# A change to a kernel

A Trainium2 kernel in raw Bass. Each change is traced through the code before it is run; then its result is given, and at the end why.

## The inputs

From the reference program:

~~~python
D_MODEL = 1024
BATCH = 1
SEQ = 512
DEPTH = 2
N_MIXERS = 2
N_LAYERS_A = (DEPTH + 1) // 2
N_LAYERS_B = DEPTH // 2
MLA_HEADS = 8
QK_NOPE = 128
QK_ROPE = 64
V_DIM = 128
Q_LORA = 384
KV_LORA = 256
ROPE_THETA = 10000.0
SWA_HEADS = 16
SWA_KV_HEADS = 4
SWA_HEAD_DIM = 64
WINDOW = 128
D_FF = 4 * D_MODEL
BLOCK_Q = 128
EPS = 1e-6
DEPTH_2 = 1
HEAD_DIM = 64
HEADS_PER_GROUP = 4
DILATED_GROUPS = ((128, 1), (512, 4), (2048, 16))
N_GROUPS = len(DILATED_GROUPS)
N_ATTN_HEADS = N_GROUPS * HEADS_PER_GROUP
ATTN_WIDTH = N_ATTN_HEADS * HEAD_DIM
ATTN_OUT_WIDTH = HEADS_PER_GROUP * HEAD_DIM
ROT_DIM = HEAD_DIM // 4
ROPE_THETA_2 = 500000.0
BLOCK = 128
POOL_WINDOWS = (2, 4, 8, 16)
POOL_GROUP_WIDTH = 128
POOL_WIDTH = len(POOL_WINDOWS) * POOL_GROUP_WIDTH
N_BRANCHES = 2
IN_WIDTH = 3 * ATTN_WIDTH + POOL_WIDTH + N_BRANCHES * D_MODEL
D_FF_2 = 2816
RMS_EPS = 1e-6
_drawn_inputs = setup_inputs
def setup_inputs(seed=0):
    out = dict(first_inputs(seed))
    for name, value in second_inputs(seed + 1).items():
        if name != "x":
            out[name + "_2"] = value
    return out
def setup_inputs(seed=0):
    import zlib
    import numpy as np
    out = dict(_drawn_inputs(seed))
    spreads = {}
    factors = {'g_mix': 5.706,
     'mla_g_q': 8.0,
     'mla_g_kv': 8.0,
     'swa_b_qkv': 8.0,
     'swa_sinks': 15.22,
     'swa_b_o': 8.0,
     'ffn1_norm_2': 6.457,
     'mix_norm_2': 6.213,
     'pool_scale_2': 18.306,
     'ffn2_norm_2': 25.495,
     'final_norm_2': 7.423}
    for name, (base, spread) in spreads.items():
        noise = np.random.default_rng([zlib.crc32(name.encode()), seed]).standard_normal(out[name].shape)
        drawn = base * np.exp(spread * noise) if base else spread * noise
        out[name] = __import__('jax').numpy.asarray(drawn.astype(out[name].dtype))
    for name, factor in factors.items():
        out[name] = (out[name] * factor).astype(out[name].dtype)
    return out
~~~

## The kernel

This version passes the check below. Parts that the changes do not touch are left out, as marked.

~~~python
import concourse.bass as bass
from concourse import mybir
from contextlib import ExitStack
S = 512
D = 1024
F32 = mybir.dt.float32
F32R = mybir.dt.float32r
I32 = mybir.dt.int32
ALU = mybir.AluOpType
ACT = mybir.ActivationFunctionType
AX = mybir.AxisListType
EPS = 1e-6
# ... lines 13 to 16 left out
FULL = slice(0, 512)
HALF = (slice(0, 256), slice(256, 512))
def flat(w):
    if w is None:
# ... lines 21 to 24 left out
class Queues:
# ... lines 26 to 28 left out
    def _add(self, eng, sem, by, fn, waits):
        tok = None
        if sem is not None:
# ... lines 32 to 35 left out
    def act(self, fn, *waits):
        return self._add("act", "act", 1, fn, waits)
    def dve(self, fn, *waits):
        return self._add("dve", "dve", 1, fn, waits)
    def pe(self, fn, *waits, sig=False):
        return self._add("pe", "pe" if sig else None, 1, fn, waits)
# ... lines 42 to 47 left out
    def play(self, eng, engine, sems):
        seen = {}
        for waits, fn, sem, by in self.q[eng]:
# ... lines 51 to 55 left out
            if sem is not None:
                ins.then_inc(sems[sem], by)
class Ring:
    def __init__(self, n):
        self.ids, self.at, self.rel, self.busy = list(range(n)), 0, [None] * n, set()
# ... lines 61 to 64 left out
    def take(self):
        for _ in self.ids:
            i = self.next()
            self.at += 1
            if i not in self.busy:
                return i
        assert False, "no slot is free"
def bass_two_blocks(nc, A, out):
# ... lines 73 to 75 left out
    with ctx:
        base = -(-nc.sbuf_base // 64) * 64
        at = [base]
        def place(nbytes):
            o = at[0]
            at[0] += nbytes
            return o
        names = [0]
        def sb(shape, dt, offset):
            names[0] += 1
            return nc.alloc_sbuf_tensor_at(f"t{names[0]}", shape, dt, offset=offset)
        o_raw = place(NRAW * 8 * KB)
        o_hi = place(NW * 8 * KB)
        o_lo = place(NW * 8 * KB)
        o_x = place(16 * KB)
        o_h = place(32 * KB)
        AR = place(66 * KB + 512)
        o_tmp = place(NTMP * 2 * KB)
        o_r = place(2 * KB)
        o_ssq = place(2 * KB)
        o_acc = place(4 * KB)
        o_c = place(4 * 512)
# ... lines 98 to 104 stand in the diff
        WLO = [sb([128, 2048], F32R, o_lo + i * 8 * KB) for i in range(NW)]
        X = sb([128, 8, S], F32, o_x)
        HHI = sb([128, 8, S], F32R, o_h)
        HLO = sb([128, 8, S], F32R, o_h + 16 * KB)
        TMP = [sb([128, S], F32, o_tmp + i * 2 * KB) for i in range(NTMP)]
        TMPR = [sb([128, S], F32R, o_tmp + i * 2 * KB) for i in range(NTMP)]
        RT = sb([128, S], F32, o_r)
        SSQ = sb([128, S], F32, o_ssq)
        ACC = sb([128, D], F32, o_acc)
        ACCR = sb([128, D], F32R, o_acc)
        CONST = sb([128, 3, 128], F32, o_c)
        ident, causal, rot = CONST[:, 0, :], CONST[:, 1, :], CONST[:, 2, :]
        ONESR = sb([128, 128], F32R, o_c + 3 * 512)
        ones = ONESR[:, :].bitcast(F32)
        VEC = sb([128, 116], F32, o_v)
# ... lines 120 to 125 stand in the diff
        XIN = sb([128, 4, D], F32, AR)
        V1 = sb([115, 128], F32, AR + 16 * KB)
        V2 = sb([96, 128], F32, AR + 17 * KB)
        V0 = sb([8, 128], F32, AR + 18 * KB)
        SC = sb([128, 8], F32, AR + 19 * KB)
        CC = sb([128, 8], F32, AR + 19 * KB + 64)
        POS = sb([128, S], I32, AR + 20 * KB)
        PA = sb([128, S], F32, AR + 22 * KB)
# ... lines 134 to 139 left out
        t_const = dma("const", CONST[:, 0:3, :], A["k_const"])
# ... lines 141 to 143 left out
        for name, ap, k in (
# ... lines 145 to 153 left out
            ("final_norm", A["final_norm_2"].rearrange("(j p) -> j p", p=128), 8),
# ... lines 155 to 172 left out
        def col(name, j=0, k=1):
            return VEC[:, rows[name] + j:rows[name] + j + k]
        invf = VEC[:, 115:116]
        SILUC = sb([128, 8], F32, o_st + 64 * 4)
        SUMS = sb([128, 8], F32, o_st + 72 * 4)
        b = banks.take()
        t = pe(lambda e, b=b: e.transpose(PS[:, b, 0:8], V0[:, :], ident[0:8, 0:8]), t_c, t_const, sig=True)
        t_e = act(lambda e, b=b: e.activation(SC[:, :], PS[:, b, 0:8], ACT.Exp, scale=-1.0), t)
        t = dve(lambda e: e.tensor_scalar(CC[:, :], SC[:, :], 1.0, None, ALU.add), t_e)
        t = dve(lambda e: e.reciprocal(SC[:, :], CC[:, :]), t)
        t_silu = dve(lambda e, b=b: e.tensor_tensor(SILUC[:, :], PS[:, b, 0:8], SC[:, :], ALU.mult), t)
        banks.rel[b] = [t_e, t_silu]
        t = dve(lambda e: e.memset(TMP[0][:, 0:128], 1.0))
        t_ones = dve(lambda e: e.tensor_copy(ONESR[:, :], TMP[0][:, 0:128]), t)
        tmps.rel[0] = t_ones
# ... lines 188 to 196 left out
        def weight(name, ap, kt, ncol, parts=None):
            plan.append(dict(kind="w", name=name, ap=ap, kt=kt, nc=ncol, parts=parts))
        def ada(l, v, kind="a"):
            w = A["w_ada"][l].rearrange("(k p) n -> p k n", p=128)
            for u in range(4):
                plan.append(dict(kind=kind, l=l, v=v, u=u, kt=2, nc=D,
                                 ap=w[:, 2 * u:2 * u + 2, v * D:(v + 1) * D]))
        def load():
# ... lines 205 to 210 left out
            ap, dst = it["ap"], it["rawv"]
# ... lines 212 to 216 left out
        def take_tmp():
            for _ in range(NTMP):
                i = tmps.take()
                if tmps.rel[i] != "held":
                    break
            rel, tmps.rel[i] = tmps.rel[i], "held"
            assert rel != "held"
            return i, TMP[i], rel
        def begin_mod(l, v, t_acc):
            held = []
            for hf in range(2):
                cs = slice(512 * hf, 512 * hf + 512)
                i, _, rel = take_tmp()
                th = act(lambda e, i=i, cs=cs: e.activation(TMPR[i][:, :], ACC[:, cs], ACT.Copy), t_acc, rel)
                tl = dve(lambda e, i=i, cs=cs: e.tensor_tensor(ACCR[:, cs], ACC[:, cs], TMPR[i][:, :].bitcast(F32),
# ... lines 232 to 234 left out
        def end_mod(l, v, held):
            dst = MOD[:, l, v * 8:v * 8 + 8]
            freed = []
            for hf, (i, cs, th, tl) in enumerate(held):
# ... lines 239 to 241 left out
                t = pe(lambda e, b=b, cs=cs: e.matmul(PS[:, b, :], ONESR[:, :], ACCR[:, cs], start=False, stop=True),
                       tl, sig=True)
# ... lines 244 to 261 left out
        def turn_row(l, v, t_row):
# ... lines 263 to 274 left out
            dst = MOD[:, l, v * 8:v * 8 + 8]
# ... lines 276 to 281 left out
        def split(later=False):
# ... lines 283 to 316 left out
            else:
                i = w_ring.take()
                it["slot"] = i
                width = it.get("wide", it["nc"])
# ... lines 321 to 478 left out
        for _ in range(NRAW):
# ... lines 480 to 488 left out
        def hs(cs):
            return [i for i in range(2) if cs == FULL or cs == HALF[i]]
        def mm3(o, wh, wl, xh, xl, first, last, waits, sig):
            pe(lambda e: e.matmul(o, wh, xh, start=first, stop=False), waits)
            pe(lambda e: e.matmul(o, wh, xl, start=False, stop=False))
            return pe(lambda e: e.matmul(o, wl, xh, start=False, stop=last), sig=sig)
        def linear(name, nunits, outs, xs, evac, swap=False, halves=False, mid=None, frees_h=False, first=None):
            its = []
            parts = HALF if halves else (FULL,)
            for hf, cs in enumerate(parts):
                tiles = [n for n in range(len(outs)) if not (swap and halves) or n // 2 == hf]
                bk = {}
                for n in tiles:
                    bk[n] = banks.take()
                    banks.busy.add(bk[n])
                k0 = 0
                for u in range(nunits):
                    if hf == 0:
                        its.append(use(name, 1 if first and u == 0 else 9))
                        if first and u == 0:
                            first()
# ... lines 510 to 512 left out
                    for n in tiles:
                        c, w = outs[n]
                        o = PS[:, bk[n], 0:w] if swap else PS[:, bk[n], cs]
                        for k in range(it["kt"]):
                            xh, xl, tx = xs(k0 + k, n, cs)
                            wh, wl = it["hi"][:, k, c:c + w], it["lo"][:, k, c:c + w]
                            end = k == it["kt"] - 1
                            waits = [it["ready"], tx, banks.rel[bk[n]] if u == 0 and k == 0 else None]
                            sig = end and (last_unit or n == tiles[-1])
                            first, last = u == 0 and k == 0, last_unit and end
                            if swap:
                                t = mm3(o, xh, xl, wh, wl, first, last, waits, sig)
                            else:
                                t = mm3(o, wh, wl, xh, xl, first, last, waits, sig)
# ... lines 527 to 534 stand in the diff
                        if last_unit and n == tiles[-1] and frees_h:
                            for i in hs(cs):
                                h_rel[i] = t
                    k0 += it["kt"]
                    if hf == len(parts) - 1:
                        done(it, t)
        x_tok = [[None, None] for _ in range(8)]
        h_tok = [[None, None] for _ in range(8)]
        h_rel = [None, None]
        ssq_rel, ssq_t = [None, None], [None, None]
        ssq2_rel, ssq2_t = [None, None], [None, None]
        r_rel = [None, None]
        SSQ2 = sb([128, S], F32, AR + 64 * KB)
        def x_at(j, cs):
            return [x_tok[j][i] for i in hs(cs)]
# ... lines 550 to 556 stand in the diff
                          [rel_t[i] for i in hs(cs)])
                for i in hs(cs):
                    acc_t[i] = new
                return
            i, tm, rel = take_tmp()
            ts = act(lambda e: e.activation(tm[:, cs], src, ACT.Square, scale=scale), t, rel)
            def add():
                new = on(lambda e: e.tensor_tensor(acc[:, cs], acc[:, cs], tm[:, cs], ALU.add), ts,
                          [acc_t[f] for f in hs(cs)])
# ... lines 566 to 591 stand in the diff
                    i, tm, free = take_tmp()
                    t = dve(lambda e, j=j, tm=tm: e.scalar_tensor_tensor(tm[:, cs], X[:, j, cs], gain(j), R[:, cs],
                                                                         ALU.mult, ALU.mult), free, t_r, x_at(j, cs),
                            t_mod)
                    if shift is None:
                        th = act(lambda e, j=j, tm=tm: e.activation(HHI[:, j, cs], tm[:, cs], ACT.Copy), t, after)
                    else:
                        th = act(lambda e, j=j, tm=tm: e.activation(HHI[:, j, cs], tm[:, cs], ACT.Identity,
                                                                    bias=shift(j)), t, after, t_mod)
                    held[j] = (i, tm, t, th)
                    for i in hs(cs):
                        rel[i] = t
                if j > chunks.start:
                    p = j - 1
                    i, tm, t, th = held.pop(p)
                    if shift is None:
                        tl = (pool if p % 2 else dve)(lambda e, p=p, tm=tm: e.tensor_tensor(HLO[:, p, cs], tm[:, cs],
                                                                       HHI[:, p, cs].bitcast(F32), ALU.subtract),
                                 t, th, after)
                    else:
                        tl = dve(lambda e, p=p, tm=tm: e.scalar_tensor_tensor(HLO[:, p, cs], tm[:, cs], shift(p),
                                                                              HHI[:, p, cs].bitcast(F32), ALU.add,
                                                                              ALU.subtract), t, th, after)
                    tmps.rel[i] = [th, tl]
                    for i in hs(cs):
                        h_tok[p][i] = [th, tl]
        def modulation(l, v):
            while not ((l, v) in mod_tok and (l, v + 1) in mod_tok):
                if late:
                    late.pop(0)[1]()
                else:
# ... lines 623 to 644 stand in the diff
            ts = slice(n * 128, n * 128 + 128)
            return HHI[:, k, ts], HLO[:, k, ts], h_tok[k][n // 2]
        def two_parts(hi, lo, src, t, *after):
            th = act(lambda e: e.activation(hi, src, ACT.Copy), t, after)
            tl = dve(lambda e: e.tensor_tensor(lo, src, hi.bitcast(F32), ALU.subtract), t, th, after)
            return [th, tl]
        def add_x(j, o, scale, t, t_scale, cs, stats=True):
            t = dve(lambda e: e.scalar_tensor_tensor(X[:, j, cs], o, scale, X[:, j, cs], ALU.mult, ALU.add),
                    t, x_at(j, cs), t_scale)
            for i in hs(cs):
                x_tok[j][i] = t
            add_up()
# ... lines 657 to 661 left out
        def closing(norm):
            return dict(halves=True, mid={(1, 0, 1): lambda: norm(0)})
        def opening(norm, at=2):
            return dict(halves=True, first=lambda: norm(2), mid={(0, 0, at): lambda: norm(1)})
        def rotated(o, t, cosv, sinv, rotm, t_tab, then, cs=FULL):
            i, tm, rel = take_tmp()
            ta = act(lambda e: e.activation(tm[:, cs], o, ACT.Copy), t, rel)
            def turn():
                b2 = banks.take()
                banks.busy.add(b2)
                tp = pe(lambda e: e.matmul(PS[:, b2, cs], rotm, tm[:, cs], start=True, stop=True), ta, banks.rel[b2],
                        t_tab, sig=True)
                t1 = pool(lambda e: e.tensor_tensor(tm[:, cs], tm[:, cs], cosv, ALU.mult), ta, tp, t_tab)
                t2 = dve(lambda e: e.tensor_tensor(PS[:, b2, cs], PS[:, b2, cs], sinv, ALU.mult), tp, t_tab)
                def finish():
                    t3 = dve(lambda e: e.tensor_tensor(tm[:, cs], tm[:, cs], PS[:, b2, cs], ALU.add), t1, t2)
                    banks.busy.discard(b2)
                    banks.rel[b2] = t3
                    tmps.rel[i] = then(tm[:, cs], t3, cs)
# ... lines 681 to 683 left out
        def stacked(dst, src, e_half, t, *after):
            a, b = slice(64 * e_half, 64 * e_half + 64), slice(64 - 64 * e_half, 128 - 64 * e_half)
            th = act(lambda e: e.activation(dst[a, :], src[a, :], ACT.Copy), t, after)
            tl = dve(lambda e: e.tensor_tensor(dst[b, :], src[a, :], dst[a, :].bitcast(F32), ALU.subtract), t, th,
                     after)
            return [th, tl]
        def doubled(hi, lo, src, e_half, t, *after, both=True):
            a = slice(64 * e_half, 64 * e_half + 64)
            b = slice(64 - 64 * e_half, 128 - 64 * e_half)
            th = act(lambda e: e.activation(hi[a, :], src[a, :], ACT.Copy), t, after)
            out = [th, act(lambda e: e.activation(hi[b, :], src[a, :], ACT.Copy), t, after)]
            for rows in (a, b)[:1 + both]:
                out.append(dve(lambda e, rows=rows: e.tensor_tensor(lo[rows, :], src[a, :], hi[a, :].bitcast(F32),
                                                                    ALU.subtract), t, th, after))
            return out
        def masked_max(P, src, mask, st, t, *waits, first=-3.0e38):
            return dve(lambda e: e.tensor_tensor_reduce(out=P, in0=src, in1=mask, scale=1.0, scalar=first, op0=ALU.add,
                                                        op1=ALU.max, accum_out=st), t, waits)
        for j in range(8):
            b = banks.take()
            for t4 in range(4):
                t = pe(lambda e, j=j, b=b, t4=t4: e.transpose(PS[:, b, t4 * 128:(t4 + 1) * 128],
                                                              XIN[:, t4, j * 128:(j + 1) * 128], ident),
                       t_x, t_const, banks.rel[b] if t4 == 0 else None, sig=(t4 == 3))
            t = act(lambda e, j=j, b=b: e.activation(X[:, j, :], PS[:, b, :], ACT.Copy), t)
            banks.rel[b] = t
            x_tok[j] = [t, t]
            add_up()
            sumsq(j, X[:, j, :], t, on=pool)
            if j % 2:
                split()
        b = banks.take()
        pe(lambda e, b=b: e.transpose(PS[:, b, 0:115], V1[:, :], ident[0:115, 0:115]), t_vec, t_const, banks.rel[b])
        t = pe(lambda e, b=b: e.transpose(PS[:, b, 128:224], V2[:, :], ident[0:96, 0:96]), sig=True)
        t_cols.append(dve(lambda e, b=b: e.tensor_copy(VEC[:, 0:115], PS[:, b, 0:115]), t))
        t_cols.append(dve(lambda e, b=b: e.tensor_copy(MOD[:, :, :].rearrange("p l v -> p (l v)"), PS[:, b, 128:224]), t))
        banks.rel[b] = t_cols[1]
# ... lines 721 to 727 stand in the diff
        C3 = TWO_PI - C1 - C2
        MAGIC = 12582912.0
        t_tab, t_arena = [], []
        def rope_angles():
            t = pool(lambda e: e.tensor_copy(PA[:, :], POS[:, :]), t_vec)
            t_ang = pool(lambda e: e.tensor_scalar(PB[:, :], PA[:, :], invf, None, ALU.mult), t)
            for dst, quarter in ((SIN, 0.0), (COS, 0.25)):
                t = pool(lambda e, quarter=quarter: e.tensor_scalar(PA[:, :], PB[:, :], 1.0 / TWO_PI, quarter, ALU.mult,
                                                                    ALU.add), t_ang)
                t = pool(lambda e: e.tensor_scalar(PC[:, :], PA[:, :], MAGIC, None, ALU.add), t)
                t = pool(lambda e: e.tensor_scalar(PA[:, :], PC[:, :], MAGIC, None, ALU.subtract), t)
                t_n, cur = t, PB
                for c, out in ((C1, PD), (C2, dst), (C3, PD)):
                    t = pool(lambda e, c=c: e.tensor_scalar(PC[:, :], PA[:, :], -c, None, ALU.mult), t)
                    t = pool(lambda e, out=out, cur=cur: e.tensor_tensor(out[:, :], PC[:, :], cur[:, :], ALU.add), t)
                    cur = out
                t = pool(lambda e, quarter=quarter: e.tensor_scalar(PC[:, :], PD[:, :], quarter * TWO_PI, 3.1415925,
                                                                    ALU.add, ALU.min), t)
                t = pool(lambda e, dst=dst: e.tensor_scalar(dst[:, :], PC[:, :], -3.1415925, None, ALU.max), t)
                t_tab.append(t)
        def rope_end():
            angles = list(t_tab)
            t_tab[:] = [act(lambda e, T=T: e.activation(T[:, :], T[:, :], ACT.Sin), angles) for T in (SIN, COS)]
            t_arena.extend(now("pe", "dve", "act", "pool"))
        rope_angles()
        split()
        split()
# ... lines 755 to 761 stand in the diff
        QRS = sb([128, 4, S], F32R, AR + 32 * KB)
        CQH = sb([128, 3, S], F32R, AR + 40 * KB)
        CQL = sb([128, 3, S], F32R, AR + 46 * KB)
        CKH = sb([128, 2, S], F32R, AR + 52 * KB)
        CKL = sb([128, 2, S], F32R, AR + 56 * KB)
        PBUF = [sb([128, 1280], F32, AR + c * KB) for c in (52, 57, 40, 45)]
        PSLOT = [0, 1, 0, 1, 2, 3, 0, 1]
        PT5 = [sb([128, 256], F32, AR + (50 + i) * KB) for i in range(2)]
# ... lines 770 to 772 left out
        def low_rank(n, gain, hi, lo, width, toks):
            held = []
            def evac(m, o, t, cs):
                if cs != HALF[1]:
                    held.append([*take_tmp(), []])
                i, tm, rel, ts = held[m]
                t = act(lambda e: e.activation(tm[:, cs], o, ACT.Copy), t, rel)
                ts.append(t)
# ... lines 781 to 797 stand in the diff
        ck_evac, ck_scale, ck_norm = low_rank(2, lambda j: col("g_kv", j), CKH, CKL, 256, ck_tok)
        linear("dq", 2, list(three), hx, cq_evac, halves=True, mid={(1, 0, 0): rope_end, (1, 0, 2): lambda: cq_scale(0)})
        def kr_then(tm, t, cs):
            kr_tok.extend(two_parts(KRH[:, cs], KRL[:, cs], tm, t, ssq_rel, r_rel))
            return list(kr_tok)
        kr_later = []
        def dkv_evac(n, o, t, cs):
            if n < 2:
                return ck_evac(n, o, t, cs)
            add_up()
            ta = rotated(o, t, COS[:, cs], SIN[:, cs], rot, t_tab, kr_then, cs)
            kr_later.append(later.pop())
# ... lines 810 to 838 left out
        for hb in range(2):
            it = use("ukv")
            for hh in range(4):
                h = 4 * hb + hh
                b = banks.take()
# ... lines 844 to 851 left out
            for t4 in range(4):
                b = banks.take()
                ts = slice(t4 * 128, t4 * 128 + 128)
                o = PS[:, b, :].rearrange("p (h c) -> p h c", c=128)
                for k in range(2):
                    t = mm3(o, CKH[:, k, ts], CKL[:, k, ts], vh[:, k, :, 128:256], vl[:, k, :, 128:256],
                            k == 0, k == 1, [banks.rel[b] if k == 0 else None], k == 1)
                tv = act(lambda e, hb=hb, t4=t4, o=o: e.activation(VV[:, 4 * hb:4 * hb + 4, t4, :], o, ACT.Copy), t,
                         t_arena)
                banks.rel[b] = tv
                vv_tok[(hb, t4)] = tv
            done(it, t)
        MSCALE = 192.0 ** -0.5
        SPOS = {3: (0, 0, 512), 2: (1, 0, 384), 0: (2, 0, 256), 1: (2, 256, 256)}
# ... lines 866 to 872 left out
        def m_scores(h):
# ... lines 874 to 890 left out
            for i in (3, 2, 0, 1):
                bk, c, _ = SPOS[i]
# ... lines 893 to 925 left out
        def m_turn(h):
            P = PBUF[PSLOT[h]]
            tl = {}
            for j in (0, 1, 3, 2):
                bk, c = TPOS[j]
                assert bk not in banks.busy, banks.busy
                for i in range(j, 4):
                    t = pe(lambda e, bk=bk, c=c, i=i, j=j: e.transpose(
                        PS[:, bk, c + (i - j) * 128:c + (i - j) * 128 + 128],
                        P[:, POFF[i] + j * 128:POFF[i] + j * 128 + 128], ident), banks.rel[bk], soft[h][i],
                        sig=(i == 3))
# ... lines 937 to 1039 left out
        def ff(l, norm, closing_norm, extra=None):
            hid_rel[:] = [now("pe", "dve", "act")] * 2
            def up(q):
                for n2 in range(2):
                    def evac(n, o, t, cs, n2=n2):
                        i, tm, rel = take_tmp()
                        ta = act(lambda e: e.activation(tm[:, cs], o, ACT.Relu), t, rel)
                        td = dve(lambda e: e.tensor_tensor(tm[:, cs], tm[:, cs], tm[:, cs], ALU.mult), ta)
# ... lines 1048 to 1077 left out
        QS = sb([128, 16, S], F32R, AR)
# ... lines 1079 to 1092 left out
        def q_evac(half):
            def evac(n, o, t, cs):
                out = []
                for e_half in range(2):
                    h = 8 * half + 2 * n + e_half
                    a, b = slice(64 * e_half, 64 * e_half + 64), slice(64 - 64 * e_half, 128 - 64 * e_half)
                    src, bias, d = o[a, :], col("bq", h)[a, :], QS[:, h, cs]
                    th = act(lambda e, d=d, a=a, src=src, bias=bias: e.activation(d[a, :], src, ACT.Identity, bias=bias),
                             t, t_arena, t_cols)
                    tl = dve(lambda e, d=d, a=a, b=b, src=src, bias=bias: e.scalar_tensor_tensor(
# ... lines 1103 to 1135 left out
        def s_scores(h):
# ... lines 1137 to 1143 left out
            for n in range(4):
# ... lines 1145 to 1149 left out
                t = pe(lambda e, o=o, qs=qs, ks=ks: e.matmul(o, QS[:, h, qs], KL[:, g, ks], start=False, stop=True),
                       sig=True)
# ... lines 1152 to 1162 left out
        def s_exps(h):
            st = ST[:, 16 * (h % 4):16 * (h % 4) + 16]
            t, te = max_tok[h], []
            for n in range(4):
                te.append(act(lambda e, n=n: e.activation(s_block(h, n), s_block(h, n), ACT.Exp,
                                                          bias=st[:, 4 + n:5 + n], scale=0.125, accum_out=st[:, 8 + n:9 + n]), t))
# ... lines 1169 to 1176 left out
        SPAIRS = [(0, 0, 0)] + [(n, w, n - 1 + w) for n in range(1, 4) for w in range(2)]
        def s_turn(h):
            pt2_of[h] = []
            for bk, lo, hi in ((2, 0, 4), (3, 4, 7)):
                for m in range(lo, hi):
                    n, w, _ = SPAIRS[m]
# ... lines 1183 to 1185 left out
                i, tm, rel = take_tmp()
                c = 128 * (hi - lo)
                if lo == 0 or h % 4:
                    t2 = act(lambda e, bk=bk, c=c, tm=tm: e.activation(tm[:, 0:c], PS[:, bk, 0:c], ACT.Copy), t, rel)
                else:
                    t2 = dve(lambda e, bk=bk, c=c, tm=tm: e.tensor_copy(tm[:, 0:c], PS[:, bk, 0:c]), t, rel)
                banks.rel[bk] = t2
                pt2_of[h].append((i, tm, t2))
            sb_rel[h % 4] = t
        def s_values(h):
            g = h // 4
            ob, off = 6 + (h // 2) % 2, 64 * (h % 2)
            for m, (n, w, kb) in enumerate(SPAIRS):
                i, tm, t = pt2_of[h][m // 4]
                tv = pe(lambda e, n=n, m=m, kb=kb, tm=tm, w=w: e.matmul(
                    PS[off:off + 64, ob, 128 * n:128 * n + 128], SV[:, kb, 64 * g:64 * g + 64],
                    tm[:, 128 * (m % 4):128 * (m % 4) + 128], start=(m == 0 or w == 0), stop=(m == 0 or w == 1)),
                    t, banks.rel[ob], sv_tok[kb], sig=(m == 6))
            for i, tm, t in pt2_of[h]:
                tmps.rel[i] = tv
            if h % 2:
                banks.rel[ob] = tv
        def s_out(j):
            ob = 6 + j % 2
            t = banks.rel[ob]
            th = act(lambda e: e.activation(HHI[:, j, :], PS[:, ob, :], ACT.Copy), t, t_h)
# ... lines 1212 to 1215 left out
        for t4 in range(4):
            b = banks.take()
            ts = slice(128 * t4, 128 * t4 + 128)
            for k in range(8):
                it = (ia, ib)[k // 4]
                t = mm3(PS[:, b, 0:256], HHI[:, k, ts], HLO[:, k, ts], it["hi"][:, k % 4, 256:512],
                        it["lo"][:, k % 4, 256:512], k == 0, k == 7, [banks.rel[b] if k == 0 else None], k == 7)
            sv_tok[t4] = dve(lambda e, t4=t4, b=b: e.tensor_tensor(SV[:, t4, :], PS[:, b, 0:256], BV[:, :], ALU.add), t,
# ... lines 1224 to 1237 left out
        for h in range(16):
# ... lines 1239 to 1248 left out
            if h == 13:
                ssq_rel[:] = r_rel[:] = now("dve") * 2
# ... lines 1251 to 1255 left out
        def so_evac(n2):
            return lambda n, o, t, cs: add_x(4 * n2 + n, o, MOD[:, 1, 16 + 4 * n2 + n:17 + 4 * n2 + n], t,
                                             mod_tok[(1, 2)], cs)
        linear("so", 2, list(four), ox, so_evac(0))
        norm = mod_norm(1, 1)
        linear("so", 2, list(four), ox, so_evac(1), frees_h=True, **closing(norm))
        def g_final(j):
            return col("g_final", j)
        def weighted(j, cs, t):
# ... lines 1265 to 1288 stand in the diff
        def glu(norm, closing_norm, between=None):
            hid_rel[:] = [now("pe", "dve", "act")] * 2
            def evac(i_hid, j, b1, b3, t1, t3, cs):
                i, tm, rel = take_tmp()
                ta = act(lambda e: e.activation(tm[:, cs], PS[:, b1, cs], ACT.Silu), t1, rel)
                td = dve(lambda e: e.tensor_tensor(tm[:, cs], tm[:, cs], PS[:, b3, cs], ALU.mult), ta, t3)
                banks.rel[b1], banks.rel[b3] = ta, td
                banks.busy.difference_update((b1, b3))
                tmps.rel[i] = hidden(i_hid, j, tm, td, cs)
            def up(blk):
                for c in range((4, 4, 3)[blk]):
                    parts = HALF if blk == 0 and c == 0 else (FULL,)
                    its = []
                    for hf, cs in enumerate(parts):
                        bk = [banks.take() for _ in range(4)]
                        banks.busy.update(bk)
                        tk = []
                        for w, name in enumerate(("w1", "w3")):
# ... lines 1307 to 1311 left out
                            for n in range(2):
                                b = bk[2 * w + n]
                                for k in range(8):
                                    ws = slice(128 * n, 128 * n + 128)
# ... lines 1316 to 1341 left out
        glu(final_norm, norm, first_norm_of_x)
# ... lines 1343 to 1346 left out
        DV = sb([128, 4, 768], F32, AR + 36 * KB)
# ... lines 1348 to 1375 left out
        def v_evac(c, w):
            def evac(n, o, t, cs):
                tv = act(lambda e: e.activation(DV[:, n, c:c + w], o, ACT.Copy), t, t_arena)
# ... lines 1379 to 1384 left out
        TALL = PS[:, 3:6, :].rearrange("p n k -> p (n k)")
# ... lines 1386 to 1433 left out
        def d_turn(s):
# ... lines 1435 to 1439 left out
            for q in range(-(-n // 4)):
# ... lines 1441 to 1446 left out
                src = TALL[:, 128 * c0:128 * c1]
                if q == 1:
                    t2 = dve(lambda e, tm=tm, w=w, src=src: e.tensor_copy(tm[:, 0:w], src), t, rel)
                else:
                    t2 = act(lambda e, tm=tm, w=w, src=src: e.activation(tm[:, 0:w], src, ACT.Copy), t, rel)
# ... lines 1452 to 1454 left out
        def d_values(s):
# ... lines 1456 to 1460 left out
            for c, (g, kb) in enumerate(bl):
                vc = 64 * (4 * g + j)
                _, tm, t = pt3_of[s][c // 4]
                tv = pe(lambda e, c=c, kb=kb, vc=vc, tm=tm: e.matmul(
# ... lines 1465 to 1482 left out
        PZ = sb([128, 2, 16 + S], F32, AR + 4 * KB)
        DH = sb([128, 4, S], F32R, AR + 9 * KB)
        DL = sb([128, 4, S], F32R, AR + 17 * KB)
        CNT = sb([128, 4, S], F32, AR + 25 * KB)
# ... lines 1487 to 1489 left out
        PZC = [sb([128, S], F32, c) for c in (o_acc, o_acc + 2 * KB, AR + 17 * KB, AR + 19 * KB)]
# ... lines 1491 to 1498 left out
        def pz_pool(n):
            cur = act(lambda e: e.activation(PZ[:, 0, 16:16 + S], PZC[n][:, :], ACT.Copy), pz_tok[n], pz_rel, t_pz)
            for step in range(n + 1):
                w = 1 << step
                src, dst = step % 2, 1 - step % 2
                cur = dve(lambda e, w=w, src=src, dst=dst: e.tensor_tensor(
# ... lines 1505 to 1508 left out
            t1 = pool(lambda e: e.tensor_tensor(tm2[:, :], PZ[:, fin, 16:16 + S], CNT[:, n, :], ALU.mult), cur, t_pz,
                      rel2)
            pz_rel[0] = t1
            t2 = pool(lambda e: e.tensor_tensor(tm2[:, :], tm2[:, :], PZC[n][:, :], ALU.subtract), t1, pz_tok[n])
# ... lines 1513 to 1549 left out
        GA = [sb([128, S], F32, AR + (25 + 2 * n) * KB) for n in range(4)]
# ... lines 1551 to 1553 left out
        def pool_out():
            it = use("pw")
            for g in range(4):
                b = banks.take()
                t = mm3(PS[:, b, :], it["hi"][:, g, :], it["lo"][:, g, :], DH[:, g, :], DL[:, g, :], True, True,
                        [it["ready"], d_tok[g], banks.rel[b]], True)
                i, tm, rel = take_tmp()
                t1 = dve(lambda e, g=g, b=b, tm=tm: e.tensor_scalar(tm[:, :], PS[:, b, :], col("pool_scale", g), None,
                                                                    ALU.mult), t, rel)
                banks.rel[b] = t1
                y_tok[g] = two_parts(YH[:, g, :], YL[:, g, :], tm[:, :], t1, t_att)
                tmps.rel[i] = y_tok[g]
# ... lines 1566 to 1568 left out
        for n2 in range(2):
# ... lines 1570 to 1573 left out
            def ba_evac(n, o, t, cs):
                a_tok[n] = dve(lambda e: e.tensor_tensor(GA[n][:, :], GA[n][:, :], o, ALU.mult), t, g_tok[n])
                return a_tok[n]
            def gp_evac(n, o, t, cs):
                i, tm, rel = take_tmp()
# ... lines 1579 to 1581 left out
            def bp_evac(n, o, t, cs, n2=n2):
                j = 4 * n2 + n
                i, tm, ta = gp[n]
                t1 = dve(lambda e: e.tensor_tensor(tm[:, :], tm[:, :], o, ALU.mult), t, ta)
                t2 = dve(lambda e: e.tensor_tensor(tm[:, :], tm[:, :], GA[n][:, :], ALU.add), t1, a_tok[n])
                ga_rel[n] = t2
                m_tok[j] = two_parts(MH[j][:, :], ML[j][:, :], tm[:, :], t2, t_pool)
                tmps.rel[i] = m_tok[j]
                return t1
# ... lines 1591 to 1597 left out
        ssq_rel[:] = r_rel[:] = h_rel[:] = now("pe") * 2
        def m_x(k, n, cs):
            return MH[k][:, cs], ML[k][:, cs], m_tok[k]
        norm = plain_norm("ffn2_norm")
        for n2 in range(2):
            linear("out", 2, list(four), m_x, lambda n, o, t, cs: add_x(4 * n2 + n, o, 1.0, t, None, cs),
                   **(closing(norm) if n2 else {}))
        OUT = sb([128, 4, D], F32, AR + 32 * KB)
        def last_norm(hf):
# ... lines 1607 to 1617 stand in the diff
                last_norm(1)
            for t4 in (2 * hf, 2 * hf + 1):
                t_o = []
                for jb in range(2):
                    b = banks.take()
                    for jj in range(4):
                        t = pe(lambda e, b=b, t4=t4, jj=jj, j=4 * jb + jj: e.transpose(
                            PS[:, b, jj * 128:jj * 128 + 128], X[:, j, t4 * 128:t4 * 128 + 128], ident),
                            x_tok[4 * jb + jj][hf], banks.rel[b], sig=(jj == 3))
                    dst = OUT[:, t4, 512 * jb:512 * jb + 512]
                    if jb:
                        t = dve(lambda e, b=b, dst=dst: e.tensor_copy(dst, PS[:, b, :]), t, hid_rel[1])
                    else:
                        t = act(lambda e, b=b, dst=dst: e.activation(dst, PS[:, b, :], ACT.Copy), t, hid_rel[1])
# ... lines 1632 to 1638 left out
        def _(e):
# ... lines 1640 to 1642 left out
        def _(e):
            Q.play("act", e, sems)
        @block.vector
        def _(e):
            Q.play("dve", e, sems)
        @block.tensor
        def _(e):
            Q.play("pe", e, sems)
        @block.gpsimd
        def _(e):
# ... lines 1653 to 1658 left out
def shape_constants():
# ... lines 1660 to 1664 left out
    ident = np.eye(128, dtype=f)
# ... lines 1666 to 1676 left out
    BIG = f(1.0e37)
# ... lines 1678 to 1680 left out
    first = np.concatenate([own, np.full((128, 128), BIG, f)], 1)
    dist = np.concatenate([first, pair], 1)
# ... lines 1683 to 1690 left out
    dcos, dsin = np.ones((128, 512), f), np.zeros((128, 512), f)
# ... lines 1692 to 1715 left out
~~~

## The check

Each version is built for the chip and then run in the instruction-level simulator with its race detector on. The run must end, and the outputs must be finite and agree with the reference within bounds. A version can fail by a data race, a semaphore race, a deadlock, NaN or inf, wrong values, a read of memory that it has not written, or a refusal by the build. The simulator fills memory that was never written with NaN and refuses most reads of bytes that still belong to an earlier tile.

## Change 1, to the kernel above

~~~diff
--- before.py
+++ after.py
@@ -98,7 +98,7 @@
         o_v = place(120 * 4)
         o_mod = place(2 * 48 * 4)
         o_gs = place(4 * 8 * 4)
-        o_st = place(80 * 4)
+        o_st = place(96 * 4)
         assert at[0] <= nc.sbuf_usable_end, at[0]
         RAW = [sb([128, 2048], F32, o_raw + i * 8 * KB) for i in range(NRAW)]
         WHI = [sb([128, 2048], F32R, o_hi + i * 8 * KB) for i in range(NW)]
@@ -120,6 +120,7 @@
         MOD = sb([128, 2, 48], F32, o_mod)
         GS = sb([128, 4, 8], F32, o_gs)
         ST = sb([128, 64], F32, o_st)
+        RS = sb([128, 16], F32, o_st + 80 * 4)
         PS = ctx.enter_context(nc.psum_tensor("PS", [128, 8, 512], F32))
         tmps = Ring(NTMP)
         banks = Ring(8)
@@ -527,8 +528,6 @@
                         flush()
                         if last_unit:
                             banks.rel[bk[n]] = evac(n, o, t, cs)
-                            if n == tiles[-1]:
-                                add_up()
                             banks.busy.discard(bk[n])
                         if mid and (hf, u, n) in mid:
                             mid[(hf, u, n)]()
@@ -550,7 +549,7 @@
         adds = []
         def add_up():
             while adds:
-                adds.pop(0)()
+                adds.pop(0)[-1]()
         def sumsq(j, src, t, cs=FULL, acc=SSQ, acc_t=ssq_t, rel_t=ssq_rel, scale=1.0, on=dve):
             if j == 0:
                 new = act(lambda e: e.activation(acc[:, cs], src, ACT.Square, scale=scale), t,
@@ -566,26 +565,60 @@
                 tmps.rel[i] = new
                 for f in hs(cs):
                     acc_t[f] = new
-            adds.append(add)
-        def rsqrt(src, t, n, dst, cs, after):
+            adds.append((acc, cs, tm, i, ts, add))
+        EPSC = RS[:, 8:9]
+        t_eps = dve(lambda e: e.memset(EPSC, EPS))
+        rs_rel = [None, None]
+        def sums(cs, acc, acc_t, rel_t, b, c):
+            mine, hf = None, HALF.index(cs)
+            for entry in [entry for entry in adds if entry[0] is acc]:
+                adds.remove(entry)
+                if entry[1] == cs:
+                    mine = entry
+                else:
+                    entry[-1]()
+            for m in range(2):
+                ts = slice(cs.start + 128 * m, cs.start + 128 * m + 128)
+                o = PS[:, b, c + m:c + m + 1]
+                t = pe(lambda e, o=o, ts=ts: e.matmul(o, acc[:, ts], ones[:, 0:1], start=True, stop=mine is None),
+                       acc_t[hf], t_ones, banks.rel[b], sig=(m == 1))
+                if mine:
+                    t = pe(lambda e, o=o, ts=ts: e.matmul(o, mine[2][:, ts], ones[:, 0:1], start=False, stop=True),
+                           mine[4], sig=(m == 1))
+            if mine:
+                tmps.rel[mine[3]] = t
+            acc_t[hf] = rel_t[hf] = t
+            return t
+        def spread(col0, t, o, *after):
             i, tm, rel = take_tmp()
-            t = dve(lambda e: e.tensor_scalar(tm[:, cs], src, 1.0 / n, EPS, ALU.mult, ALU.add), t, rel)
-            t_read = t
-            t = act(lambda e: e.activation(tm[:, cs], tm[:, cs], ACT.Sqrt), t)
-            t = dve(lambda e: e.reciprocal(dst[:, cs], tm[:, cs]), t, after)
-            tmps.rel[i] = t
-            return t_read, t
-        def rstd(n, cs=FULL):
-            add_up()
+            for m in range(2):
+                td = dve(lambda e, m=m: e.tensor_scalar(tm[:, 128 * m:128 * m + 128], ident,
+                                                        RS[:, col0 + m:col0 + m + 1], None, ALU.mult), t, t_const, rel)
+            t = tmps.rel[i] = pe(lambda e: e.matmul(o, ones, tm[:, 0:256], start=True, stop=True), td, t_ones, after,
+                                 sig=True)
+            return t, td
+        def hold():
             b = banks.take()
-            t = pe(lambda e: e.matmul(PS[:, b, cs], ones, SSQ[:, cs], start=True, stop=True),
-                   [ssq_t[i] for i in hs(cs)], t_ones, banks.rel[b], sig=True)
-            for i in hs(cs):
-                ssq_rel[i] = t
-            banks.rel[b], t = rsqrt(PS[:, b, cs], t, n, RT, cs, [r_rel[i] for i in hs(cs)])
-            return t
-        def normed(cs, gain, shift, t_r, t_mod, R=RT, rel=r_rel, chunks=range(8)):
+            banks.busy.add(b)
+            return dict(R=PS[:, b, :], b=b, rel=[None, None], t=[])
+        def let_go(r):
+            banks.rel[r["b"]] = r["rel"]
+            banks.busy.discard(r["b"])
+        def rstd(n, cs, r=None):
+            hf = HALF.index(cs)
+            r = r or hold()
+            b = banks.take()
+            t = sums(cs, SSQ, ssq_t, ssq_rel, b, 0)
+            v = RS[:, 4 * hf:4 * hf + 2]
+            t = banks.rel[b] = act(lambda e: e.activation(v, PS[:, b, 0:2], ACT.Sqrt, bias=EPSC, scale=1.0 / n), t, t_eps,
+                                   rs_rel[hf])
+            t = dve(lambda e: e.reciprocal(v, v), t)
+            t, rs_rel[hf] = spread(4 * hf, t, r["R"][:, cs], banks.rel[r["b"]])
+            r["t"].append(t)
+            return r
+        def normed(cs, gain, shift, r, t_mod, chunks=range(8)):
             held = {}
+            R, t_r, rel = r["R"], r["t"], r["rel"]
             after = [h_rel[i] for i in hs(cs)]
             for j in range(chunks.start, chunks.stop + 1):
                 if j < chunks.stop:
@@ -623,22 +656,24 @@
                     split()
             return [mod_tok[(l, v)], mod_tok[(l, v + 1)]]
         def in_steps(scale, write):
-            t_r = []
+            rs = []
             def go(step):
                 if step < 2:
-                    t_r.append(scale(step))
-                write(HALF[step % 2], t_r[-1], (range(4), range(8), range(4, 8))[step])
+                    rs.append(scale(step))
+                write(HALF[step % 2], rs[-1], (range(4), range(8), range(4, 8))[step])
+                if step:
+                    let_go(rs[-1])
             return go
         def plain_norm(name):
             return in_steps(lambda hf: rstd(D, HALF[hf]),
-                            lambda cs, t_r, chunks: normed(cs, lambda j: col(name, j), None, t_r, None, chunks=chunks))
+                            lambda cs, r, chunks: normed(cs, lambda j: col(name, j), None, r, None, chunks))
         def mod_norm(l, part):
             v = 3 * part
             t_mod = modulation(l, v)
             return in_steps(lambda hf: rstd(D, HALF[hf]),
-                            lambda cs, t_r, chunks: normed(cs, lambda j: GS[:, 2 * l + part, j:j + 1],
-                                                           lambda j: MOD[:, l, 8 * v + j:8 * v + j + 1], t_r, t_mod,
-                                                           chunks=chunks))
+                            lambda cs, r, chunks: normed(cs, lambda j: GS[:, 2 * l + part, j:j + 1],
+                                                         lambda j: MOD[:, l, 8 * v + j:8 * v + j + 1], r, t_mod,
+                                                         chunks))
         def hx(k, n, cs):
             return HHI[:, k, cs], HLO[:, k, cs], [h_tok[k][i] for i in hs(cs)]
         def hx_tok(k, n, cs):
@@ -721,7 +756,7 @@
         late.pop(0)[1]()
         split()
         split()
-        t_r = rstd(D)
+        first_r = [rstd(D, cs) for cs in HALF]
         settle(True)
         TWO_PI = 6.283185307179586
         C1, C2 = 6.28125, 0.0019350051879882812
@@ -755,7 +790,8 @@
         t_mod = modulation(0, 0)
         for hf in range(2):
             ahead()
-            normed(HALF[hf], lambda j: GS[:, 0, j:j + 1], lambda j: MOD[:, 0, j:j + 1], t_r, t_mod)
+            normed(HALF[hf], lambda j: GS[:, 0, j:j + 1], lambda j: MOD[:, 0, j:j + 1], first_r[hf], t_mod)
+            let_go(first_r[hf])
         VV = sb([128, 8, 4, 128], F32, AR)
         QNH = sb([128, 4, S], F32R, AR + 16 * KB)
         QNL = sb([128, 4, S], F32R, AR + 24 * KB)
@@ -781,17 +817,19 @@
                 add_up()
                 sumsq(m, tm[:, cs], t, cs)
                 return t
-            t_r = []
+            r = {}
             def scale_of(hf):
-                t_r.append(rstd(width, HALF[hf]))
+                r.update(rstd(width, HALF[hf], r))
             def norm():
                 for j, (i, tm, _, ts) in enumerate(held):
-                    t1 = dve(lambda e, j=j, tm=tm: e.scalar_tensor_tensor(tm[:, :], tm[:, :], gain(j), RT[:, :],
-                                                                          ALU.mult, ALU.mult), ts, t_r, ssq_t)
-                    r_rel[0] = r_rel[1] = t1
+                    t1 = dve(lambda e, j=j, tm=tm: e.scalar_tensor_tensor(tm[:, :], tm[:, :], gain(j),
+                                                                          r["R"], ALU.mult, ALU.mult), ts, r["t"],
+                             ssq_t)
+                    r["rel"][:] = [t1, t1]
                     tt = two_parts(hi[:, j, :], lo[:, j, :], tm[:, :], t1, t_arena)
                     tmps.rel[i] = tt
                     toks.append(tt)
+                let_go(r)
             return evac, scale_of, norm
         cq_tok, ck_tok, kr_tok = [], [], []
         cq_evac, cq_scale, cq_norm = low_rank(3, lambda j: col("g_q", j), CQH, CQL, 384, cq_tok)
@@ -1265,24 +1303,33 @@
             sumsq(j, X[:, j, cs], t, cs, SSQ2, ssq2_t, ssq2_rel, g_final(j), pool)
         G2 = sb([128, 8], F32, o_st + 64 * 4)
         t_g2 = dve(lambda e: e.tensor_tensor(G2[:, :], col("g_final", 0, 8), col("ffn1_norm", 0, 8), ALU.mult), t_cols)
+        t_rt = []
         def final_scale(hf):
             cs = HALF[hf]
-            t_r = rstd(D, cs)
-            b = banks.take()
-            t = pe(lambda e: e.matmul(PS[:, b, cs], ones, SSQ2[:, cs], start=True, stop=True), ssq2_t[hf],
-                   banks.rel[b], sig=True)
-            i, tm, rel = take_tmp()
-            t1 = dve(lambda e: e.tensor_tensor(tm[:, cs], PS[:, b, cs], RT[:, cs], ALU.mult), t, t_r, rel)
-            banks.rel[b] = t1
-            t2 = dve(lambda e: e.tensor_tensor(tm[:, cs], tm[:, cs], RT[:, cs], ALU.mult), t1)
-            tmps.rel[i], t3 = rsqrt(tm[:, cs], t2, D, SSQ2, cs, t)
-            return dve(lambda e: e.tensor_tensor(SSQ2[:, cs], SSQ2[:, cs], RT[:, cs], ALU.mult), t3)
-        final_norm = in_steps(final_scale, lambda cs, t_r, chunks: normed(cs, lambda j: G2[:, j:j + 1], None, t_r, t_g2,
-                                                                          SSQ2, ssq2_rel, chunks))
+            r, b = hold(), banks.take()
+            sums(cs, SSQ, ssq_t, ssq_rel, b, 0)
+            t = sums(cs, SSQ2, ssq2_t, ssq2_rel, b, 2)
+            both, first = RS[:, 4 * hf:4 * hf + 2], RS[:, 4 * hf + 2:4 * hf + 4]
+            tv = dve(lambda e: e.tensor_scalar(first, PS[:, b, 0:2], 1.0 / D, EPS, ALU.mult, ALU.add), t, rs_rel[hf])
+            t = banks.rel[b] = dve(lambda e: e.scalar_tensor_tensor(both, first, EPS * D, PS[:, b, 2:4], ALU.mult,
+                                                                    ALU.add), tv)
+            t = act(lambda e: e.activation(both, both, ACT.Sqrt, scale=1.0 / D), t)
+            t = dve(lambda e: e.reciprocal(both, both), t)
+            t, _ = spread(4 * hf, t, r["R"][:, cs], banks.rel[r["b"]])
+            r["t"].append(t)
+            t = act(lambda e: e.activation(first, first, ACT.Sqrt), t)
+            t = dve(lambda e: e.reciprocal(first, first), t)
+            b2 = banks.take()
+            t, rs_rel[hf] = spread(4 * hf + 2, t, PS[:, b2, cs], banks.rel[b2])
+            banks.rel[b2] = act(lambda e: e.activation(RT[:, cs], PS[:, b2, cs], ACT.Copy), t, r_rel[hf])
+            t_rt.append(banks.rel[b2])
+            return r
+        final_norm = in_steps(final_scale,
+                              lambda cs, r, chunks: normed(cs, lambda j: G2[:, j:j + 1], None, r, t_g2, chunks))
         def first_norm_of_x():
             for j in range(8):
                 t = dve(lambda e, j=j: e.scalar_tensor_tensor(X[:, j, :], X[:, j, :], g_final(j), RT[:, :], ALU.mult,
-                                                              ALU.mult), x_tok[j], ssq_t, ssq2_t)
+                                                              ALU.mult), x_tok[j], ssq_t, ssq2_t, t_rt)
                 x_tok[j] = [t, t]
                 r_rel[:] = [t, t]
         ff(1, norm, lambda: final_norm, weighted)
@@ -1607,11 +1654,14 @@
             if hf > 1:
                 return
             cs = HALF[hf]
-            t_r = rstd(D, cs)
+            r = rstd(D, cs)
             for j in range(8):
                 x_tok[j][hf] = dve(lambda e, j=j: e.scalar_tensor_tensor(X[:, j, cs], X[:, j, cs],
-                                                                         col("final_norm", j), RT[:, cs], ALU.mult,
-                                                                         ALU.mult), t_r, x_tok[j][hf], ssq_t[hf])
+                                                                         col("final_norm", j), r["R"][:, cs],
+                                                                         ALU.mult, ALU.mult), r["t"], x_tok[j][hf],
+                                       ssq_t[hf])
+            r["rel"][hf] = x_tok[7][hf]
+            let_go(r)
         glu(norm, last_norm)
         for hf in range(2):
             if hf:
~~~

### Trace

1. Hunks in order.
 - `o_st` grows from 80 to 96 floats (+64 bytes a partition); `RS` is [128,16] at `o_st + 80*4`.
 - `linear` loses the `add_up()` after its last tile.
 - `adds` holds tuples `(acc, cs, tm, i, ts, add)`.
 - `rsqrt` goes; `sums`, `spread`, `hold`, `let_go` and `EPSC` arrive; `rstd` works per half and leaves its result in a held PSUM bank; `normed` takes `r`.
 - `in_steps`, `plain_norm` and `mod_norm` pass `r`, with `let_go` at steps 1 and 2.
 - The first norm uses two holds.
 - `low_rank` shares one hold between halves.
 - `final_scale` is rewritten; RT is written from PSUM; `first_norm_of_x` also waits on `t_rt`.
 - `last_norm` reads `r["R"]`.

2. RS space. SILUC covers columns 64..71 and SUMS 72..79 of `o_st`; RS covers 80..95, exactly the new 16. Used columns are 0..7 and 8 (EPSC). Growth is 64 bytes; NRAW, NW and NTMP are left out, so no total can be formed.

3. Does `sums` compute the right number? `e.matmul(o, acc[:, ts], ones[:, 0:1], ...)` gives `acc.T @ 1`: 128 output partitions, one column, the sum over features of each token. For hf=1, m=0, ts is 256..384 and o is column c; m=1 takes 384..512 and column c+1. The pending square is in `tm[:, cs]`, and `mine[2][:, ts]` lies inside that half. Index 2 is tm, 3 the slot, 4 the act token.

4. The `start` flags. m=0 starts column c, then `mine` adds to it with start=False. m=1 starts column c+1, clearing the bank's written bits. The Trainium skill's PSUM page says that only bits are cleared, not data, and that trouble needs a group still open. Column c is already complete, so its value stays. The c=2 call in `final_scale` clears bits again after columns 0 and 1 are complete. Closed.

5. Can two pending entries have the same acc and cs, so that `mine` loses one? `add_x` calls `add_up()` before its new entry; the low-rank evac runs `add_up()` then `sumsq(m, ...)`; the opening loop calls `add_up()` before `sumsq(j, ...)`. So at most one SSQ entry is open, plus one SSQ2 entry from `weighted`, which differs in `entry[0] is acc`. The opening entry has cs FULL, not equal to HALF[0], so `entry[-1]()` runs it for all columns before `acc_t[hf]` is read. The second half finds nothing and uses `stop=mine is None`, true. Closed.

6. Who now orders the square's read of X or tm, without the last add? PE waits `mine[4]`, and `acc_t[hf] = rel_t[hf] = t` makes that PE token the value of `ssq_t`. `low_rank`'s in-place scaling, `first_norm_of_x` and `last_norm` all wait on `ssq_t`. Earlier squares precede adds chained through `acc_t`, which PE also waits for. The slot is freed with the same PE token. The next j=0 square waits `rel_t`. Closed.

7. `spread`: tm block m is `ident * RS[:, col0+m]`, a diagonal. `ones.T @ tm[:, 0:256]` puts v_q in column q on every partition, 256 columns for a 256-wide `o`. DVE waits `t`, `t_const` and the slot's release; PE waits `td`, the later of two DVE writes on one queue, and `t_ones`. Lambdas that run later bind m by default argument and use names not rebound. The other terms of each sum are zeros and finite.

8. RS reuse. `v` is written by ACT after `rs_rel[hf]`, the last DVE read; the reciprocal waits for ACT, and `spread` waits for the reciprocal explicitly. The vector page warns that a scalar operand from the preceding same-engine op is stale without a semaphore; the wait is there. EPSC is written by the memset whose `t_eps` the Sqrt waits on. `sqrt(sum/n + EPS)` is the old formula.

9. PSUM operands. `normed`, `low_rank` and `last_norm` use `scalar_tensor_tensor` with X or tm in SBUF and R in PSUM, so one PSUM tensor each, all on DVE. The pool op in `normed` touches only tm, HHI and HLO. The PSUM page forbids GpSimd there and two PSUM tensor inputs on VectorE; neither occurs.

10. Bank collision on a held bank. In `in_steps` each half has its own bank. `low_rank` puts both halves in one: `r or hold()` takes a bank on the first call, since `{}` is false, and reuses it on the second. The readers wait on `r["t"]` with both PE tokens, so no DVE read overlaps the second write. The second start clears bits only.

11. Order of steps. `closing` calls norm(0), `opening` calls norm(2) then norm(1). Step 0 appends rs[0] and writes chunks 0..3 of HALF[0]; step 2 writes chunks 4..7 with rs[-1]=rs[0] and lets go; step 1 appends rs[1], writes all eight chunks of HALF[1] and lets go. Each release carries the `rel` list with the last DVE read.

12. Bank count. Closing at (1,0,1) with `rstd`: four tile banks, one held, one for sums: 6. Opening at step 1: four, one, one: 6, since rs[0] is free. In `glu` with `final_scale`: four busy, one held, b and b2: 7. In dkv: three tiles, at most two holds, perhaps two rotation banks and b: 8 at the worst. The fixed-bank users come later; `m_turn` asserts that its bank is not busy. The calls of `cq_norm` and `ck_norm`, where those holds end, are among lines left out.

13. Temporary slots. A pending square is held from the tile's end to the norm step that runs its `sums`, one slot more, two with `weighted`. `sums` releases it before `spread` takes one. NTMP is left out, so the margin cannot be counted.

14. `final_scale` algebra. The old result is `R1 / sqrt(ss2*R1^2/D + EPS)`, equal to `1/sqrt(ss2/D + EPS*first)` with first = ss/D + EPS. The new `both = first*EPS*D + ss2`, then `Sqrt(scale=1/D)` and a reciprocal, gives the same. RT gets 1/sqrt(first), as before.

15. `final_scale` order. tv waits for the second `sums`, which follows the first on PE; matmuls complete in program order. The `both` write waits tv. ACT on `first` comes after the PE spread token, itself after DVE's reads. The RT copy waits for PE and `r_rel[hf]`, and its token enters `t_rt`. `first_norm_of_x` waits on `t_rt`. Its call site in `glu` is left out; it previously needed both halves in RT, so the same place fills the list.

16. KRH and KRL wait on `ssq_rel` and `r_rel`. SSQ's release is now the PE read token; RT has no reader before `final_scale`, so an empty `r_rel` loses nothing. All waits name tokens already made, so the added chain PE, ACT, DVE, PE forms no cycle.

17. Weighing: no printed line gives a fault. The riskiest new access is DVE's read of a held bank during a linear layer; `banks.busy.add(b)`, `r["t"]` and the release in `let_go` close it. What remains is the slot margin, the bank margin around dkv and the small growth of space. The forecast is a pass.

Verdict before the run: it passes the check (chance of passing: 82 in 100).

### Result

The version passed the check.

## Why change 1 passed

A near version produced NaN or inf:

~~~text
NonfiniteError: dt.float32@t10_58_set:[[4096, 128], [1, 512]]_acted has 1435 nonfinite elements, 2.18963623046875%
~~~

From that version to this one:

~~~diff
--- before.py
+++ after.py
@@ -1314,14 +1314,14 @@
             t = banks.rel[b] = dve(lambda e: e.scalar_tensor_tensor(both, first, EPS * D, PS[:, b, 2:4], ALU.mult,
                                                                     ALU.add), tv)
-            t = act(lambda e: e.activation(both, both, ACT.Square, scale=1.0 / D), t)
+            t = act(lambda e: e.activation(both, both, ACT.Sqrt, scale=1.0 / D), t)
             t = dve(lambda e: e.reciprocal(both, both), t)
             t, _ = spread(4 * hf, t, r["R"][:, cs], banks.rel[r["b"]])
             r["t"].append(t)
-            t = act(lambda e: e.activation(first, first, ACT.Square), t)
+            t = act(lambda e: e.activation(first, first, ACT.Sqrt), t)
             t = dve(lambda e: e.reciprocal(first, first), t)
-            b = banks.take()
-            t, rs_rel[hf] = spread(4 * hf + 2, t, PS[:, b, cs], banks.rel[b])
-            banks.rel[b] = act(lambda e, b=b: e.activation(RT[:, cs], PS[:, b, cs], ACT.Copy), t, r_rel[hf])
-            t_rt.append(banks.rel[b])
+            b2 = banks.take()
+            t, rs_rel[hf] = spread(4 * hf + 2, t, PS[:, b2, cs], banks.rel[b2])
+            banks.rel[b2] = act(lambda e: e.activation(RT[:, cs], PS[:, b2, cs], ACT.Copy), t, r_rel[hf])
+            t_rt.append(banks.rel[b2])
             return r
         final_norm = in_steps(final_scale,
~~~

The change holds in `final_scale` because its formula and its deferred reads stay consistent. `first` is ss/D + EPS. `both` is ss2 + EPS·D·first, so `ACT.Sqrt` with `scale=1.0 / D` and the reciprocal give 1/sqrt(ss2/D + EPS·first), the old product. RT gets 1/sqrt(first).

The lambdas for `first` and `both` read `PS[:, b, 0:2]` and `PS[:, b, 2:4]` only when `play` runs, after all of `final_scale` has been traced. The deciding rule is Python's: a closure looks up `b` at call time. `b2 = banks.take()` keeps `b` on the bank that `sums` filled.

The near version differs in two ways. `b = banks.take()` sends both deferred reads to the later bank, whose contents those sums did not produce. `ACT.Square` in both places turns the inverse root into an inverse square. The message reports 1435 nonfinite elements in a view of 128 by 512 with row step 4096. That fits one chunk of a [128, 8, 512] tensor, likely X scaled by RT or updated later, but it names no instruction. Neither edit was run alone, so their shares are not separated.

The held banks are kept by `banks.busy.add(b)` until `let_go`, and `normed` waits on `r["t"]`.

The trace in hindsight. The forecast was right. Steps 8, 14 and 15 carried the arithmetic and the waits: EPS·D times `first` plus ss2, under a root scaled by 1/D, does reproduce the old factor. Step 7 tested name rebinding only for `spread`; step 15 never tested which bank the deferred `b` reads name, and `b2` is what keeps them right. Step 12's counts of 6, 6 and 7 recount; its 8 for dkv rested partly on left-out lines, as did step 13's slot margin, step 2's space and step 15's call site in `glu`. The build and the simulator run settle these for this version; they say nothing of a chip.

To carry over. Where instructions are recorded as lambdas and replayed later, check that every bank name read inside one is bound by default argument or not rebound further down the same function, and recompute the formula when a normalisation is merged.
